# A change to a kernel

A Trainium2 kernel in raw Bass. Each change is traced through the code before it is run; then its result is given, and at the end why.

## The inputs

From the reference program:

~~~python
D_MODEL = 1024
BATCH = 1
SEQ = 128
DEPTH = 1
DEC_BATCH = 1
DEC_SEQ = 512
PAST_LEN = 128
GRID_W = 64
N_HEADS = 8
QK_DIM = 64
V_DIM = 2 * QK_DIM
QK_COLS = N_HEADS * 2 * QK_DIM
V_COLS = N_HEADS * V_DIM
AXIS_DIM = QK_DIM // 2
ROPE_BASE = 10000.0
CONV_W = D_MODEL
CONV_K = 3
N_GROUPS = 4
EXPERTS_PER_GROUP = 4
N_EXPERTS = N_GROUPS * EXPERTS_PER_GROUP
TOP_K = 2
D_EXPERT = 512
Q_BLOCK = 128
IN_COLS = 3 * CONV_W + 2 * QK_COLS + V_COLS + 2 * D_MODEL
EPS = 1e-6
kernel_name = "hybrid_diffusion_conv_diffattn_hmoe_step"
_drawn_inputs = setup_inputs
def setup_inputs(seed: int = 0) -> dict:
    key = jax.random.key(seed)
    ks = jax.random.split(key, 32)
    f32 = jnp.float32
    def nrm(k, shape, scale=1.0):
        return jax.random.normal(k, shape, f32) * scale
    d = D_MODEL
    return {
        "x_prompt": nrm(ks[0], (BATCH, SEQ, d)),
        "x_sample": nrm(ks[1], (DEC_BATCH, DEC_SEQ, d)),
        "cache_k": nrm(ks[2], (DEC_BATCH, DEPTH, PAST_LEN, N_HEADS, 2, QK_DIM)),
        "cache_v": nrm(ks[3], (DEC_BATCH, DEPTH, PAST_LEN, N_HEADS, V_DIM)),
        "c": nrm(ks[4], (DEC_BATCH, d)),
        "c_ctx": nrm(ks[5], (d,)),
        "w_ada": nrm(ks[6], (DEPTH, d, 6 * d), d ** -0.5),
        "b_ada": nrm(ks[7], (DEPTH, 6 * d), 0.02),
        "norm1_g": 1.0 + nrm(ks[8], (DEPTH, d), 0.02),
        "w_in": nrm(ks[9], (DEPTH, d, IN_COLS), d ** -0.5),
        "conv_w": nrm(ks[10], (DEPTH, CONV_K, CONV_W), CONV_K ** -0.5),
        "w_conv_out": nrm(ks[11], (DEPTH, CONV_W, d), CONV_W ** -0.5),
        "q_norm_g": 1.0 + nrm(ks[12], (DEPTH, QK_DIM), 0.02),
        "k_norm_g": 1.0 + nrm(ks[13], (DEPTH, QK_DIM), 0.02),
        "lambda_q1": nrm(ks[14], (DEPTH, QK_DIM), 0.1),
        "lambda_k1": nrm(ks[15], (DEPTH, QK_DIM), 0.1),
        "lambda_q2": nrm(ks[16], (DEPTH, QK_DIM), 0.1),
        "lambda_k2": nrm(ks[17], (DEPTH, QK_DIM), 0.1),
        "subln_g": 1.0 + nrm(ks[18], (DEPTH, V_DIM), 0.02),
        "w_attn_out": nrm(ks[19], (DEPTH, V_COLS, d), V_COLS ** -0.5),
        "w_o": nrm(ks[20], (DEPTH, d, d), d ** -0.5),
        "norm2_g": 1.0 + nrm(ks[21], (DEPTH, d), 0.02),
        "w_grp": nrm(ks[22], (DEPTH, d, N_GROUPS), d ** -0.5),
        "b_grp": nrm(ks[23], (DEPTH, N_GROUPS), 0.01),
        "w_exp": nrm(ks[24], (DEPTH, d, N_EXPERTS), d ** -0.5),
        "b_exp": nrm(ks[25], (DEPTH, N_EXPERTS), 0.01),
        "w1": nrm(ks[26], (DEPTH, N_EXPERTS, d, D_EXPERT), d ** -0.5),
        "w3": nrm(ks[27], (DEPTH, N_EXPERTS, d, D_EXPERT), d ** -0.5),
        "w2": nrm(ks[28], (DEPTH, N_EXPERTS, D_EXPERT, d), D_EXPERT ** -0.5),
    }
def setup_inputs(seed=0):
    import zlib
    import numpy as np
    out = dict(_drawn_inputs(seed))
    spreads = {}
    factors = {'q_norm_g': 6.288,
     'k_norm_g': 2.826,
     'lambda_q1': 8.0,
     'lambda_q2': 4.457,
     'lambda_k2': 3.253,
     'subln_g': 13.319,
     'b_grp': 15.51,
     'b_exp': 14.283,
     'cache_k': 8.0,
     'cache_v': 8.0,
     'norm2_g': 3.943}
    for name, (base, spread) in spreads.items():
        noise = np.random.default_rng([zlib.crc32(name.encode()), seed]).standard_normal(out[name].shape)
        drawn = base * np.exp(spread * noise) if base else spread * noise
        out[name] = __import__('jax').numpy.asarray(drawn.astype(out[name].dtype))
    for name, factor in factors.items():
        out[name] = (out[name] * factor).astype(out[name].dtype)
    return out
~~~

## The kernel

This version passes the check below. Parts that the changes do not touch are left out, as marked.

~~~python
import math
from contextlib import ExitStack
import numpy as np
import concourse.bass as bass
from concourse import mybir
P = 128
D = 1024
N_LAT = 512
N_CTX = 128
T = N_LAT + N_CTX
NT = T // P
CTX = NT - 1
KT = D // P
HEADS = 8
QK = 64
# ... lines 16 to 20 left out
EXPERTS = 16
EGROUPS = 4
FF = 512
SLOTS = 128
SLOT_BITS = 7
CHUNKS = T // SLOTS
CH = 4096
PAIR_ROWS = 1024
PAIRS_ALL = 2 * PAIR_ROWS
# ... lines 30 to 41 left out
ROWS = sum(n for _, n in ROW.values())
# ... lines 43 to 52 left out
def psum_jobs():
# ... lines 54 to 86 left out
    last = NT - 1
    jobs += [("rank", last - 1, "dve"), ("x2T", 2 * last + 1, "act"), ("logitT", last, "act"), ("route", last, "dve"), ("rank", last, "dve")]
    return jobs + [("count", 0, "dve")]
JOBS = psum_jobs()
INDEX = {(kind, n): j for j, (kind, n, _) in enumerate(JOBS)}
EMPTIED = []
_count = {"dve": 0, "act": 0}
for _, _, _who in JOBS:
    _count[_who] += 1
    EMPTIED.append((_who, _count[_who]))
# ... lines 97 to 102 stand in the diff
    if kind == "ada":
        return INDEX[name]
    if kind == "o":
        return INDEX[("wo", 2 * NT - 2 + n)]
    if kind in ("conv", "attn"):
        return INDEX[({"conv": "cv", "attn": "at"}[kind], 4 * n + 3)]
# ... lines 109 to 114 left out
def build(nc, io):
    f32, i32, u32 = mybir.dt.float32, mybir.dt.int32, mybir.dt.uint32
    ALU, ACT, AX = mybir.AluOpType, mybir.ActivationFunctionType, mybir.AxisListType.X
    mult, add, sub = ALU.mult, ALU.add, ALU.subtract
    with ExitStack() as ctx:
        def sb(name, cols, dt=f32, rows=P):
            return ctx.enter_context(nc.sbuf_tensor(name, [rows, cols], dt))
        def sem(name):
            return ctx.enter_context(nc.semaphore(name))
        ring = sb("weight_ring", W_SLOTS * CH)
        x_sb = sb("x", NT * D)
        cols = sb("cols", COLS)
        rows = sb("rows", ROWS)
        mod = sb("mod", 96)
        rwts = sb("router_weights", KT * 20)
        ident = sb("ident", P)
# ... lines 131 to 137 stand in the diff
        chunk_of = sb("chunk_of", 2 * NT, u32)
        ropeC = sb("ropeC", 2 * 4 * 64)
        ropeS = sb("ropeS", 2 * 4 * 64)
        eps = sb("eps", 1)
        neglam = sb("neglam", 8)
        qkstat = sb("qkstat", 2 * 16)
        sm = sb("softmax_stats", 4 * 8)
        ostat = sb("ostat", 2 * NT * HEADS)
# ... lines 146 to 156 stand in the diff
        pair_vals = sb("pair_values", 2 * NT)
        meta = sb("expert_counts", 48, i32)
        arena = sb("arena", 10240 + 17408)
        Z = 10240
        def at(off, n, rows_=P):
            return arena[0:rows_, off:off + n]
        hT = at(0, KT * T).rearrange("p (k t) -> p k t", k=KT)
        o_tok = at(5120, NT * D).rearrange("p (i n) -> p i n", i=NT)
        qT = at(Z, 2560).rearrange("p (h t) -> p h t", h=GROUP_HEADS)
        kT = at(Z + 2560, 3072).rearrange("p (h t) -> p h t", h=GROUP_HEADS)
        v_sb = at(Z + 5632, 3072).rearrange("p (i n) -> p i n", i=NT + 1)
# ... lines 168 to 173 stand in the diff
        kc = at(Z + 16896, 512)
        ropet = at(Z + 8704, 512)
        xn = at(5120, NT * D).rearrange("p (i n) -> p i n", i=NT)
        rowpackT = at(Z, P, 64)
        oT = at(Z, KT * T).rearrange("p (k t) -> p k t", k=KT)
        uT = at(Z + 5120, KT * T).rearrange("p (k t) -> p k t", k=KT)
        mixT = at(5120, KT * T).rearrange("p (k t) -> p k t", k=KT)
        PADW = T + 4
# ... lines 182 to 190 left out
        h2 = at(Z + 5120, NT * D).rearrange("p (i n) -> p i n", i=NT)
        x2T = at(Z, KT * T).rearrange("p (i k t) -> p i k t", i=NT, k=KT)
# ... lines 193 to 196 left out
        g_less, g_exp = at(Z + 15352, 4 * NT), at(Z + 15372, 4 * NT)
        e_less, e_exp = at(Z + 15392, NT), at(Z + 15397, NT)
        sums = at(Z + 15402, 2 * NT)
# ... lines 200 to 207 stand in the diff
        hh = at(Z + 512, 512)
        hhT = at(Z + 1024, 512).rearrange("p (k s) -> p k s", k=4)
        acc_lat = [at(Z + 1536 + 1024 * b, 1024) for b in range(2)]
        acc_ctx = [at(Z + 8192 + 1024 * b, 1024) for b in range(2)]
        gated = at(Z + 7168, 1024)
        gate2 = at(Z + 5120, 2048).rearrange("p (v n) -> p v n", v=2)
        slot = [ring[:, CH * s:CH * (s + 1)] for s in range(W_SLOTS)]
        gu_slot = [slot[2], slot[3], slot[0], slot[1]]
# ... lines 216 to 227 stand in the diff
            return w[:, 512 * n:512 * (n + 1)].rearrange("(k p) n -> p k n", p=P)
        def up_src(w, e):
            return w[e].rearrange("(k p) n -> p k n", p=P)
        def down_src(e):
            return io["w2"][e].rearrange("(k p) n -> p k n", p=P)
# ... lines 233 to 238 left out
        s_emptied = {"dve": sem("emptied_by_dve"), "act": sem("emptied_by_act")}
        s_pool, s_dve, s_act = sem("pool_steps"), sem("dve_steps"), sem("act_steps")
        s_const = sem("constants_made")
# ... lines 242 to 257 left out
        s_x2ss, s_x2sum, s_x2sd, s_h2, s_h2out = sem("x2_squares"), sem("x2_sums"), sem("x2_sqrt"), sem("h2_ready"), sem("h2_stored")
# ... lines 259 to 261 left out
        s_slot = sem("slot_tokens_ready")
        s_xg = [sem(f"tokens_gathered{b}") for b in range(XG)]
        s_T, s_xgT, s_gu, s_sg, s_hh, s_HT, s_hhT, s_d = (sem(n) for n in (
# ... lines 265 to 273 stand in the diff
        s_ofx, s_ofw, s_ofy, s_ofst = sem("more_tokens_gathered"), sem("more_weights_loaded"), sem("more_rows_put"), sem("more_rows_confirmed")
        s_outx = sem("x2_stored")
        block = ctx.enter_context(nc.Block())
        def emptied(eng, j):
            who, count = EMPTIED[j]
            eng.wait_ge(s_emptied[who], count)
        def job_done(eng, kind, n):
            eng.wait_ge(s_job, INDEX[(kind, n)] + 1)
        def job_psum(kind, n):
            return pair[INDEX[(kind, n)] % PAIRS]
        def more_chunks(eng, body):
            eng.wait_ge(s_meta, 1)
            total = eng.value_load(meta[0:1, 32:33], min_val=0, max_val=EXPERTS * CHUNKS)
            with eng.If(total > 0):
                with eng.Fori(0, EXPERTS) as e:
                    count = eng.value_load(meta[0:1, bass.ds(e, 1)], min_val=0, max_val=T)
                    base = eng.value_load(meta[0:1, bass.ds(e + 16, 1)], min_val=0, max_val=EXPERTS * CHUNKS)
                    with eng.Fori(1, CHUNKS) as c:
                        with eng.If(count > c * SLOTS):
                            body(e, c, base + c - 1)
        @block.sync
        def _(sp):
            sp.dma_start(cols[:, :], io["cols"]).then_inc(s_cols, 16)
            sp.dma_start(rows[:, :], io["rows"].to_broadcast([P, ROWS])).then_inc(s_rows, 16)
            def load_chunk(n):
                if n >= W_SLOTS:
                    sp.wait_ge(s_job, last_use(CHUNK_LIST[n - W_SLOTS]) + 1)
                sp.dma_start(slot[n % W_SLOTS].rearrange("p (k n) -> p k n", k=KT), chunk_src(CHUNK_LIST[n])).then_inc(s_w[n % W_SLOTS], 16)
            load_chunk(0)
            sp.dma_start(x_sb[:, 0:4 * D].rearrange("p (i n) -> p i n", i=4), io["x_sample"].rearrange("(i p) n -> p i n", p=P)).then_inc(s_x, 16)
            sp.dma_start(x_sb[:, 4 * D:], io["x_prompt"]).then_inc(s_x, 16)
            for n in range(1, 4):
                load_chunk(n)
            sp.dma_start(ropet, io["rope"]).then_inc(s_rope, 16)
            sp.dma_start(rwts[:, :], io["w_route"]).then_inc(s_rwts, 16)
            for n in range(4, 24):
                load_chunk(n)
            sp.wait_ge(s_rowsT, 1)
            sp.dma_start(rows_dram, rowpackT[:, :]).then_inc(s_rowsout, 16)
            sp.wait_ge(s_rowsout, 16)
            for n in range(24, 30):
                load_chunk(n)
            def mod_row(dst, r):
                return sp.dma_start(dst, rows_dram[8 * r:8 * (r + 1), :].rearrange("a b -> (a b)").unsqueeze(0).to_broadcast([P, D]))
            emptied(sp, INDEX[("cb", KT - 1)])
# ... lines 319 to 322 left out
            job_done(sp, "at", KT - 1)
            for s in range(2):
                for v in range(2):
                    mod_row(mod2[:, s, v, :], 2 * (s + 1) + v).then_inc(s_m2rows, 16)
            def load_gate_up(e, b):
                for j, w in enumerate((io["w1"], io["w3"])):
# ... lines 329 to 357 stand in the diff
                    sp.dma_start(gu_slot[j].rearrange("p (k n) -> p k n", k=KT), up_src(w, e)).then_inc(s_ofw, 16)
                sp.dma_start(down[0].rearrange("p (k n) -> p k n", k=4), down_src(e)).then_inc(s_ofw, 16)
            more_chunks(sp, more)
            job = sp.value_load(meta[0:1, 32:33], min_val=0, max_val=EXPERTS * CHUNKS)
            sp.wait_ge(s_outx, 16 * NT)
            sp.wait_ge(s_put, 32 * EXPERTS)
            with sp.If(job > 0):
                sp.wait_ge(s_ofst, job)
                sp.sem_inc(s_ofst, 1)
            sp.wait_ge(s_nk, 16 * GROUPS)
            sp.wait_ge(s_nv, 16 * GROUPS)
        @block.gpsimd
        def _(pool):
            steps = [0]
            def link(ins):
                steps[0] += 1
                ins.then_inc(s_pool, 1)
                pool.wait_ge(s_pool, steps[0])
            nc.gpsimd.memset(ones[:, :], 1.0).then_inc(s_const, 1)
            link(nc.gpsimd.memset(ident[:, :], 0.0))
            nc.gpsimd.affine_select(out=ident[:, :], in_=ident[:, :], compare_op=ALU.not_equal, fill=1.0, base=0,
                                    pattern=[[-1, P]], channel_multiplier=1).then_inc(s_const, 1)
# ... lines 380 to 387 stand in the diff
                which, i = divmod(zz, NT)
                b = z % 2
                if zz == 0:
# ... lines 391 to 393 left out
                    pool.dma_start(kc, io["cache_k"][:, GW * g:GW * (g + 1)]).then_inc(s_kc[g], 16)
                    pool.dma_start(v_sb[:, 4, :], io["cache_v"][:, GW * g:GW * (g + 1)]).then_inc(s_vc[g], 16)
                pool.wait_ge(s_zn, z + 1)
                if z >= 2:
                    job_done(pool, "qkT", z - 2)
                if z == 11:
                    pool.wait_ge(s_nk, 16)
                if i == CTX:
# ... lines 402 to 404 left out
                    if which == 1:
                        pool.wait_ge(s_zr, z + 1)
                        pool.dma_start(io["new_k"][:, GW * g:GW * (g + 1)], qk_r[b]).then_inc(s_nk, 16)
                    continue
                src = qk_n[b].rearrange("p (s x a f) -> p s x a f", s=8, x=2, a=2)
                dst = qk_r[b].rearrange("p (s x a f) -> p s x a f", s=8, x=2, a=2)
                sin = ropeS[:, 256 * which + 64 * i:256 * which + 64 * (i + 1)].rearrange("p (x a f) -> p x a f", x=2, a=2)
                nc.gpsimd.tensor_tensor(dst[:, :, :, 0, :], src[:, :, :, 1, :], sin[:, :, 0, :].unsqueeze(1).to_broadcast([P, 8, 2, 16]), mult)
                link(nc.gpsimd.tensor_tensor(dst[:, :, :, 1, :], src[:, :, :, 0, :], sin[:, :, 1, :].unsqueeze(1).to_broadcast([P, 8, 2, 16]), mult))
                pool.wait_ge(s_m1, z + 1 - (z // 5))
# ... lines 415 to 423 stand in the diff
                nc.gpsimd.indirect_dma_start(acc_ctx[b], None, io["y_prompt"], bass.IndirectOffsetOnAxis(ap=ctx_, axis=0),
                                             bounds_check=N_CTX - 1, oob_is_err=False).then_inc(signal, 16)
            def put_lat(b, lat, signal):
                nc.gpsimd.indirect_dma_start(io["y_sample"], bass.IndirectOffsetOnAxis(ap=lat, axis=0), acc_lat[b], None,
                                             bounds_check=N_LAT - 1, oob_is_err=False).then_inc(signal, 16)
            def put_ctx(b, ctx_, signal):
                nc.gpsimd.indirect_dma_start(io["y_prompt"], bass.IndirectOffsetOnAxis(ap=ctx_, axis=0), acc_ctx[b], None,
# ... lines 431 to 471 stand in the diff
                put_lat(0, idxc[:, 2:3], s_ofy)
                put_ctx(0, idxc[:, 3:4], s_ofy)
# ... lines 474 to 477 left out
        def _(act):
            A = nc.scalar.activation
            def evict(kind, n, out, in_, func=ACT.Copy):
                job_done(act, kind, n)
                return A(out, in_, func).then_inc(s_emptied["act"], 1)
            def ada_copy(n):
                if n >= 2:
                    job_done(act, "adaT", n - 2)
                evict("ada", n, ada_rows[n % 2][:, :], job_psum("ada", n)[0:2, 0:512])
# ... lines 487 to 489 left out
            for i in range(NT):
                A(xn[:, i, :], x_sb[:, D * i:D * (i + 1)], ACT.Square, accum_out=stat[:, i:i + 1]).then_inc(s_xss, 1)
            act.wait_ge(s_xss, NT)
            act.wait_ge(s_const, 4)
            A(stat[:, NT:2 * NT], stat[:, 0:NT], ACT.Sqrt, bias=eps[:, :], scale=1.0 / D).then_inc(s_xsd, 1)
            act.wait_ge(s_xrs, 1)
            for i in range(NT):
                A(xn[:, i, :], x_sb[:, D * i:D * (i + 1)], ACT.Copy, scale=stat[:, 2 * NT + i:2 * NT + i + 1]).then_inc(s_xn, 1)
# ... lines 498 to 500 left out
            for k in range(1, KT, 2):
# ... lines 502 to 505 left out
                last.then_inc(s_emptied["act"], 1)
            act.wait_ge(s_lamx, 1)
            A(neglam[:, 2:4], neglam[:, 0:2], ACT.Exp).then_inc(s_lame, 1)
            def qk_stats(z):
# ... lines 510 to 513 left out
                A(qk_s[b], job_psum("qk", z)[:, 0:512], ACT.Square).then_inc(s_sq, 1)
                act.wait_ge(s_ss, z + 1)
                A(qkstat[:, 16 * b + 8:16 * b + 16], qkstat[:, 16 * b:16 * b + 8], ACT.Sqrt, bias=eps[:, :], scale=1.0 / QK).then_inc(s_sd, 1)
            def qkT_copy(z):
# ... lines 518 to 520 left out
                if which == 0:
                    dst = qT[:, :, P * i:P * (i + 1)]
                else:
                    off = P * i if i < CTX else KEYS
                    dst = kT[:, :, off:off + P]
                evict("qkT", z, dst, src)
            for g in range(GROUPS):
# ... lines 528 to 544 left out
                act.dma_start(io["new_v"][:, GW * g:GW * (g + 1)], v_sb[:, 5, :]).then_inc(s_nv, 16)
                def probs_T(n):
# ... lines 547 to 551 left out
                    A(aT[n % 2][:, 0:w], psum[:, 3072:3072 + w], ACT.Copy).then_inc(s_aT, 1)
# ... lines 553 to 570 left out
            act.wait_ge(s_emptied["act"], EMPTIED[INDEX[("rowsT", 0)]][1])
# ... lines 572 to 580 left out
            for j in range(2 * NT):
                i, half = divmod(j, 2)
                job_done(act, "oT", j)
                A(oT[:, 4 * half:4 * half + 4, P * i:P * (i + 1)], job_psum("oT", j)[:, 0:512].rearrange("p (h t) -> p h t", h=4),
                  ACT.Copy, scale=rowpack[:, 0:1]).then_inc(s_emptied["act"], 1)
            for n in range(KT):
                if n >= 1:
                    emptied(act, INDEX[("cv", n - 1)])
                evict("gc", n, t_gc, job_psum("gc", n)[:, 0:T], ACT.Sigmoid)
                if n >= 1:
                    emptied(act, INDEX[("at", n - 1)])
                evict("ga", n, t_ga, job_psum("ga", n)[:, 0:T], ACT.Sigmoid)
            for j in range(2 * NT):
                i, half = divmod(j, 2)
                act.wait_ge(s_x2, j + 1)
                A(h2[:, i, 512 * half:512 * (half + 1)], x_sb[:, D * i + 512 * half:D * i + 512 * (half + 1)], ACT.Square,
                  accum_out=stat[:, j:j + 1]).then_inc(s_x2ss, 1)
                evict("x2T", j, x2T[:, i, 4 * half:4 * half + 4, :], job_psum("x2T", j)[:, 0:512].rearrange("p (k t) -> p k t", k=4))
                if half:
                    act.wait_ge(s_x2sum, i + 1)
                    A(stat[:, 3 * NT + i:3 * NT + i + 1], stat[:, 2 * NT + i:2 * NT + i + 1], ACT.Sqrt, bias=eps[:, :],
                      scale=1.0 / D).then_inc(s_x2sd, 1)
                    evict("logitT", i, logitT[i % 2], job_psum("logitT", i)[0:20, 0:P])
            act.wait_ge(s_h2, NT)
            act.dma_start(h2_dram[P * CTX:P * NT, :], h2[:, CTX, :]).then_inc(s_h2out, 16)
# ... lines 606 to 616 stand in the diff
            def gate(k):
                act.wait_ge(s_gu, k + 1)
                A(sg, psum[:, 1024:1536], ACT.Silu).then_inc(s_sg, 1)
            def hidden_T(k):
                act.wait_ge(s_HT, k + 1)
                A(hhT.rearrange("p k s -> p (k s)"), psum[:, 2048:2560], ACT.Copy).then_inc(s_hhT, 1)
            tokens_T(0)
            gate(0)
            tokens_T(1)
            hidden_T(0)
            with act.Fori(1, EXPERTS - 1) as e:
                gate(e)
                tokens_T(e + 1)
# ... lines 630 to 632 left out
            def more(e, c, k):
                tokens_T(k + EXPERTS)
# ... lines 635 to 638 left out
        def _(dve):
            V = nc.vector
            steps = [0]
            def link(ins):
                steps[0] += 1
                ins.then_inc(s_dve, 1)
                dve.wait_ge(s_dve, steps[0])
            V.memset(eps[:, :], EPS).then_inc(s_const, 1)
            dve.wait_ge(s_xsd, 1)
            V.reciprocal(stat[:, 2 * NT:3 * NT], stat[:, NT:2 * NT]).then_inc(s_xrs, 1)
            def ada_copy(n):
                job_done(dve, "adaT", n)
                V.tensor_tensor(mod[:, 8 * n:8 * n + 8].rearrange("p (n v) -> p n v", v=2),
                                job_psum("adaT", n)[:, 0:8].rearrange("p (n v) -> p n v", v=2),
                                col("b_ada")[:, 4 * n:4 * n + 4].unsqueeze(2).to_broadcast([P, 4, 2]), add).then_inc(s_emptied["dve"], 1)
# ... lines 654 to 659 left out
            for k in range(0, KT, 2):
# ... lines 661 to 664 left out
                last.then_inc(s_emptied["dve"], 1)
# ... lines 666 to 668 left out
            V.reduce_sum(neglam[:, 0:2], qk_s[0][:, 0:128].rearrange("p (a n) -> p a n", a=2), axis=AX).then_inc(s_lamx, 1)
# ... lines 670 to 686 left out
            def qk_norm(z):
# ... lines 688 to 692 left out
                V.reduce_sum(ss, qk_s[b].rearrange("p (s d) -> p s d", d=QK), axis=AX).then_inc(s_ss, 1)
# ... lines 694 to 699 left out
                ins.then_inc(s_emptied["dve"], 1)
# ... lines 701 to 707 left out
            for g in range(GROUPS):
# ... lines 709 to 728 left out
                for m in range(items + 3):
# ... lines 730 to 732 left out
                    if m < items:
# ... lines 734 to 739 left out
                        V.reduce_max(st[:, 0:2], S2, axis=AX, negate=True).then_inc(s_max, 1)
# ... lines 741 to 758 left out
            V.tensor_tensor(r_bias.rearrange("p (v n) -> p v n", v=2), job_psum("rbias", 0)[:, 0:40].rearrange("p (v n) -> p v n", v=2),
                            row("b_route").unsqueeze(1).to_broadcast([P, 2, 20]), add).then_inc(s_emptied["dve"], 1)
# ... lines 761 to 784 left out
            for n in range(KT):
# ... lines 786 to 790 left out
                V.tensor_tensor(t_m[b][:, N_LAT + 3:T + 3], ps[:, N_LAT:T], t_cc[b][:, N_LAT:T], mult).then_inc(s_emptied["dve"], 1)
# ... lines 792 to 798 left out
                V.tensor_tensor(uT[:, n, N_LAT:T], ps[:, N_LAT:T], t_cv[b][:, N_LAT + 2:T + 2], mult).then_inc(s_emptied["dve"], 1)
            for n in range(KT):
                emptied(dve, INDEX[("gc", n)])
                job_done(dve, "cv", n)
                V.tensor_tensor(mixT[:, n, :], job_psum("cv", n)[:, 0:T], t_gc, mult).then_inc(s_emptied["dve"], 1)
# ... lines 804 to 807 left out
                V.tensor_tensor(t_at, job_psum("at", n)[:, 0:T], t_ga, mult).then_inc(s_emptied["dve"], 1)
# ... lines 809 to 815 left out
            def residual(j):
# ... lines 817 to 820 left out
                V.tensor_tensor(t_wo, job_psum("wo", j)[:, 0:512], gate1[:, int(i == CTX), 512 * n:512 * (n + 1)],
                                mult).then_inc(s_emptied["dve"], 1)
# ... lines 823 to 837 left out
            def h2_shifted(i):
                V.tensor_tensor(h2[:, i, :], h2[:, i, :], mod2[:, 1, int(i == CTX), :], add).then_inc(s_h2, 1)
# ... lines 840 to 845 left out
            def tile_ranks(i):
                return rt[i][:, 64:66]
            def tile_places(i):
                return rt[i][:, 66:68]
            def choose(i):
# ... lines 851 to 856 left out
                V.scalar_tensor_tensor(out=logit, in0=job_psum("route", i)[:, 0:20], scalar=rstd(i), in1=r_bias[:, 20 * v:20 * (v + 1)],
                                       op0=mult, op1=add).then_inc(s_emptied["dve"], 1)
# ... lines 859 to 880 left out
                link(V.reduce_sum(tile_places(i), rt[i][:, 68:100].rearrange("p (j e) -> p j e", j=2), axis=AX))
                last = V.tensor_tensor(e_less[:, i:i + 1], m2, m1, sub)
                if i == CTX:
                    last.then_inc(s_rexp_in, 1)
            def places(i):
                job_done(dve, "rank", i)
                work = rt[i][:, 68:100].rearrange("p (j e) -> p j e", j=2)
                V.tensor_tensor(work, tile_masks(i), job_psum("rank", i)[:, 0:16].unsqueeze(1).to_broadcast([P, 2, 16]),
                                mult).then_inc(s_emptied["dve"], 1)
                emptied(dve, INDEX[("rank", i)])
                link(V.reduce_sum(tile_ranks(i), work, axis=AX))
                mine = chunk_of[:, 2 * i:2 * i + 2]
                link(V.tensor_copy(mine, tile_ranks(i)))
                link(V.tensor_scalar(mine, mine, SLOT_BITS, None, ALU.logical_shift_right))
                V.scalar_tensor_tensor(out=tile_places(i), in0=mine, scalar=1.0, in1=tile_places(i), op0=mult, op1=add)
                link(V.scalar_tensor_tensor(out=tile_ranks(i), in0=mine, scalar=-float(SLOTS), in1=tile_ranks(i), op0=mult, op1=add))
# ... lines 897 to 903 stand in the diff
            for j in range(1, 2 * NT):
                residual(j - 1)
# ... lines 906 to 919 left out
            places(NT - 1)
            dve.wait_ge(s_table, NT)
# ... lines 922 to 927 stand in the diff
            V.tensor_scalar(is_ctx[:, :], idx[:, :], float(N_LAT), None, ALU.is_ge).then_inc(s_rows_of, 1)
            dve.wait_ge(s_rexp, 1)
            gsum, whole = sums[:, 0:NT], sums[:, NT:2 * NT]
# ... lines 931 to 939 stand in the diff
                link(V.scalar_tensor_tensor(out=over, in0=counts, scalar=float(SLOTS * c), in1=over, op0=ALU.is_gt, op1=add))
            V.memset(scan, 0.0)
            link(V.memset(scan2, 0.0))
# ... lines 943 to 947 left out
            link(V.tensor_copy(meta[:, 0:16], counts))
            link(V.tensor_copy(meta[:, 16:32], a[:, 15:31]))
            V.tensor_copy(meta[:, 32:33], a[:, 31:32]).then_inc(s_meta, 1)
# ... lines 951 to 959 stand in the diff
                                       op1=add).then_inc(s_gate, 1)
            def add_rows(k, b, landed=None):
                dve.wait_ge(s_gate, k + 1)
                for half in range(2):
                    dve.wait_ge(s_d, k * 2 + (half + 1))
                    part = gated[:, 512 * half:512 * (half + 1)]
                    V.tensor_tensor(part, psum[:, 2560 + 512 * half:3072 + 512 * half], part, mult).then_inc(s_prod, 1)
                    dve.wait_ge(s_prod, k * 2 + (half + 1))
                    if landed is not None:
                        dve.wait_ge(s_acc, landed)
                    rows_ = acc_lat[b][:, 512 * half:512 * (half + 1)]
                    last = V.tensor_tensor(rows_, rows_, part, add)
# ... lines 972 to 986 stand in the diff
            more_chunks(dve, more)
        @block.tensor
        def _(pe):
            mm, tr = nc.tensor.matmul, nc.tensor.transpose
            def open_job(kind, n):
                j = INDEX[(kind, n)]
                if j >= PAIRS:
                    emptied(pe, j - PAIRS)
                return pair[j % PAIRS]
# ... lines 996 to 999 left out
            pe.wait_ge(s_const, 4)
            pe.wait_ge(s_siluc, 1)
            sc = silu_c[:, :].rearrange("p (k v) -> p k v", v=2)
            def ada(n):
                ps = open_job("ada", n)
                w = chunk(("ada", n))
                for k in range(KT):
                    last = mm(ps[0:2, 0:512], sc[:, k, :], w[:, k, :], start=(k == 0), stop=(k == KT - 1))
# ... lines 1008 to 1107 left out
            mm(ps[:, 0:40], ones[:, :], r_part, start=True, stop=True).then_inc(s_job, 1)
# ... lines 1109 to 1139 left out
            def x2_T(j):
# ... lines 1141 to 1143 left out
                for t in range(4):
                    lo = D * i + 512 * half + P * t
                    last = tr(ps[:, P * t:P * (t + 1)], x_sb[:, lo:lo + P], ident[:, :])
                last.then_inc(s_job, 1)
            def logit_T(i):
                ps = open_job("logitT", i)
                for half in range(2):
                    emptied(pe, INDEX[("x2T", 2 * i + half)])
                    for k in range(4 * half, 4 * half + 4):
                        last = mm(ps[0:20, 0:P], rw_fold[:, int(i == CTX), k, :], x2T[:, i, k, :], start=(k == 0), stop=(k == KT - 1))
# ... lines 1154 to 1158 left out
            def rank(i):
                ps = open_job("rank", i)
                pe.wait_ge(s_mask, i + 1)
                last = mm(ps[:, 0:16], tri[:, :], rt[i][:, 32:48], start=True, stop=(i == 0))
                if i:
                    last = mm(ps[:, 0:16], ones[:, :], rt[i - 1][:, 48:64], start=False, stop=True)
                last.then_inc(s_job, 1)
# ... lines 1166 to 1172 stand in the diff
                emptied(pe, INDEX[("at", n)])
            for j in range(2 * NT):
                ps = open_job("wo", j)
# ... lines 1176 to 1194 left out
            mm(ps[:, 0:16], ones[:, :], rt[NT - 1][:, 48:64], start=True, stop=True).then_inc(s_job, 1)
            emptied(pe, INDEX[("count", 0)])
            def tokens_T(k, gathered, value, b):
                pe.wait_ge(gathered, value)
                for t in range(KT):
                    last = tr(psum[:, P * t:P * (t + 1)], xg[b][:, P * t:P * (t + 1)], ident[:, :])
                last.then_inc(s_T, 1)
            def gate_up(k, loaded, value, b):
                pe.wait_ge(s_xgT, k + 1)
                pe.wait_ge(loaded, value)
                for j in range(2):
                    w = gu_slot[2 * b + j].rearrange("p (k n) -> p k n", k=KT)
                    for t in range(KT):
                        last = mm(psum[:, 1024 + 512 * j:1536 + 512 * j], xgT[:, t, :], w[:, t, :], start=(t == 0), stop=(t == KT - 1))
                last.then_inc(s_gu, 1)
            def hidden_T(k):
                pe.wait_ge(s_hh, k + 1)
                for t in range(4):
                    last = tr(psum[:, 2048 + P * t:2048 + P * (t + 1)], hh[:, P * t:P * (t + 1)], ident[:, :])
                last.then_inc(s_HT, 1)
            def down_proj(k, loaded, value, b, first=False):
# ... lines 1216 to 1220 left out
                w = down[b].rearrange("p (k n) -> p k n", k=4)
                for half in range(2):
                    for t in range(4):
                        last = mm(psum[:, 2560 + 512 * half:3072 + 512 * half], hhT[:, t, :], w[:, t, 512 * half:512 * (half + 1)],
# ... lines 1225 to 1230 stand in the diff
            gate_up(1, s_wgu[1], 32, 1)
            tokens_T(2, s_xg[2], 16, 2)
            down_proj(0, s_wd[0], 16, 0, first=True)
            hidden_T(1)
            gate_up(2, s_wgu[0], 64, 0)
            tokens_T(3, s_xg[3], 16, 3)
            down_proj(1, s_wd[1], 16, 1)
            hidden_T(2)
            with pe.Fori(0, 3) as it:
                for j in range(4):
                    e, b = 4 * it + 3 + j, (1 + j) % 2
                    gate_up(e, s_wgu[b], it * 64 + 32 * ((3 + j) // 2 + 1), b)
                    tokens_T(e + 1, s_xg[j], it * 16 + 32, j)
                    down_proj(e - 1, s_wd[1 - b], it * 32 + 16 * ((2 + j) // 2 + 1), 1 - b)
                    hidden_T(e)
            gate_up(15, s_wgu[1], 32 * 8, 1)
            down_proj(14, s_wd[0], 16 * 8, 0)
# ... lines 1248 to 1254 stand in the diff
            more_chunks(pe, more)
def rope_tables():
    grid_w, axis = 64, QK // 2
    tok = np.arange(N_LAT)
    pos = np.stack([tok // grid_w, tok % grid_w], axis=1).astype(np.float32)
    inv = (1.0 / (np.float32(10000.0) ** (np.arange(0, axis, 2, dtype=np.float32) / np.float32(axis)))).astype(np.float32)
# ... lines 1261 to 1264 left out
def kernel(**inputs):
# ... lines 1266 to 1269 left out
    def by_partition(a):
        return a.reshape(-1, P).T
    cT = np.stack([by_partition(x["c"][0]), by_partition(x["c_ctx"])], axis=2).reshape(P, 16)
# ... lines 1273 to 1276 left out
    rows = np.concatenate([x["q_norm_g"][0], x["k_norm_g"][0], x["lambda_q1"][0], x["lambda_k1"][0], x["lambda_q2"][0], x["lambda_k2"][0],
# ... lines 1278 to 1285 left out
    f32, u32 = mybir.dt.float32, mybir.dt.uint32
    io = {name: nc.dram_tensor("in_" + name, a.shape, f32, kind="ExternalInput").ap() for name, a in arrays.items()}
    outs = {"y_prompt": (N_CTX, D), "y_sample": (N_LAT, D), "new_k": (P, D), "new_v": (P, D)}
    for name, shape in outs.items():
        io[name] = nc.dram_tensor(name, shape, f32, kind="ExternalOutput").ap()
    for name, shape, dt in (("rows_scratch", (64, P), f32), ("h2_scratch", (T, D), f32), ("y_scratch", (PAIRS_ALL, D), f32),
                            ("table_scratch", (SLOTS, EXPERTS * CHUNKS), u32)):
        io[name] = nc.dram_tensor(name, shape, dt, kind="Internal").ap()
# ... lines 1294 to 1297 left out
~~~

## The check

Each version is built for the chip and then run in the instruction-level simulator with its race detector on. The run must end, and the outputs must be finite and agree with the reference within bounds. A version can fail by a data race, a semaphore race, a deadlock, NaN or inf, wrong values, a read of memory that it has not written, or a refusal by the build. The simulator fills memory that was never written with NaN and refuses most reads of bytes that still belong to an earlier tile. The race detector takes semaphore waits and drains, with what follows from them, as order. Queue order serves between TensorE's matmuls and transposes, except in the row-tile case below; on another engine it does not order a compute instruction's write after an earlier compute instruction's read, whatever the distance. It also counts as data races, when nothing orders them, two engines on one PSUM bank and 32-partition quadrant, reads included; two matmuls from different row tiles of one tiling mode into one bank and quadrant; and two Pool instructions in which different Q7 cores both read or both write the same 16 partitions, the cores being counted from each operand's start partition. A wait on an engine's compute instruction covers its earlier compute instructions. Most reads of SBUF or PSUM bytes last written under another tensor's name are refused, padding included.

## Change 1, to the kernel above

~~~diff
--- before.py
+++ after.py
@@ -97,6 +97,7 @@
 CHUNK_LIST = weight_chunks()
 CHUNK = {name: n for n, name in enumerate(CHUNK_LIST)}
 PAIRS = 4
+ORDER = list(range(EXPERTS))
 XG = 4
 def last_use(name):
     kind, n = name
@@ -131,7 +132,6 @@
         ones = sb("ones", P)
         tri = sb("tri", P)
         silu_c = sb("silu_c", 16)
-        ada_rows = [sb(f"ada_rows{b}", 512, rows=2) for b in range(2)]
         a1 = sb("scale1_g", 16)
         rowpack = sb("rowpack", 64)
         stat = sb("stat", 5 * NT)
@@ -146,11 +146,12 @@
         ramp = sb("ramp", P, u32)
         idx = sb("slot_tokens", EXPERTS * CHUNKS, u32)
         idxp = sb("slot_pairs", EXPERTS * CHUNKS, u32)
-        idx_lat = ramp[:, 0:EXPERTS * CHUNKS]
+        idx_lat = sb("slot_rows_lat", EXPERTS * CHUNKS, u32)
+        ramp80 = ramp[:, 0:EXPERTS * CHUNKS]
         idx_ctx = sb("slot_rows_ctx", EXPERTS * CHUNKS, u32)
         is_ctx = ropeC[:, 0:EXPERTS * CHUNKS]
-        w_slot = ropeC[:, 128:128 + EXPERTS + 1]
-        ctx_now = ropeC[:, 160:161]
+        w_slot = ropeC[:, 80:80 + EXPERTS * CHUNKS]
+        ctx_now, w_now = ropeC[:, 160:161], ropeC[:, 161:162]
         idxc = sb("slot_now", 4, u32)
         unused = sb("unused", 3)
         comb = sb("pair_weights", 2 * NT)
@@ -168,6 +169,7 @@
         prob = [at(Z + 8704 + 1280 * b, 1280).rearrange("p (c k) -> p c k", c=2) for b in range(2)]
         amix = [at(Z + 11264 + 640 * b, 640) for b in range(2)]
         aT = [at(Z + 12544 + 640 * b, 640) for b in range(2)]
+        ada_rows = [at(Z + 9984 + 512 * b, 512, 2) for b in range(2)]
         qk_n = [at(Z + 13824 + 512 * b, 512) for b in range(2)]
         qk_s = [at(Z + 14848 + 512 * b, 512) for b in range(2)]
         qk_r = [at(Z + 15872 + 512 * b, 512) for b in range(2)]
@@ -200,8 +202,9 @@
         logitT = [at(Z + 15424 + P * b, P, 20) for b in range(2)]
         counts, over, scan, scan2 = at(Z + 15680, 16), at(Z + 15696, 16), at(Z + 15712, 32), at(Z + 15744, 32)
         down = [at(5120, CH), at(Z + 10240, CH)]
-        slot_hot = [at(4096 + 512 * b, 2 * SLOTS).rearrange("p (j s) -> p j s", j=2) for b in range(2)]
-        pair_hot = [at(4352 + 512 * b, 2 * EXPERTS * CHUNKS).rearrange("p (j e) -> p j e", j=2) for b in range(2)]
+        hots = sb("slot_one_hots", (NT - 2) * 2 * SLOTS)
+        slot_hot = [t.rearrange("p (j s) -> p j s", j=2) for t in [hots[:, 2 * SLOTS * i:2 * SLOTS * (i + 1)] for i in range(NT - 2)] + [ropeS[:, 0:2 * SLOTS], ropeS[:, 2 * SLOTS:4 * SLOTS]]]
+        pair_hot = [at(Z + 15776 + 160 * b, 2 * EXPERTS * CHUNKS).rearrange("p (j e) -> p j e", j=2) for b in range(2)]
         xg = [at(1024 * b, 1024) for b in range(XG)]
         xgT = at(4096, 1024).rearrange("p (k s) -> p k s", k=KT)
         sg = at(Z, 512)
@@ -216,12 +219,12 @@
         psum = ctx.enter_context(nc.psum_tensor("psum", [P, 4096], f32))
         pair = [psum[:, 1024 * j:1024 * (j + 1)] for j in range(PAIRS)]
         table_psum = pair[PAIRS - 1][:, 512:512 + EXPERTS * CHUNKS]
+        weight_psum = pair[PAIRS - 2][:, 512:512 + EXPERTS * CHUNKS]
         def col(name):
             return cols[:, COL[name][0]:COL[name][0] + COL[name][1]]
         def row(name):
             return rows[:, ROW[name][0]:ROW[name][0] + ROW[name][1]]
         rows_dram, h2_dram = io["rows_scratch"], io["h2_scratch"]
-        w_dram = nc.dram_tensor("w_scratch", (PAIRS_ALL, 1), f32, kind="Internal").ap()
         def chunk_src(name):
             kind, n = name
             w = {"ada": io["w_ada"], "in": io["w_in"], "conv": io["w_conv_out"], "attn": io["w_attn_out"], "o": io["w_o"]}[kind]
@@ -265,9 +268,8 @@
             "xg_transposed", "xgT_copied", "gate_up_done", "silu_done", "hidden_ready", "hidden_transposed", "hiddenT_copied", "down_done"))
         s_gate, s_prod = sem("slot_gates_ready"), sem("y_gated")
         s_ylat, s_y = sem("lat_rows_added"), sem("ctx_rows_added")
-        s_wfill = sem("pair_weights_filled")
-        s_comb, s_wout, s_rows_of = sem("pair_weights_ready"), sem("pair_weights_stored"), sem("slot_rows_ready")
-        s_ws = [sem(f"slot_weights_gathered{b}") for b in range(XG)]
+        s_whot, s_wtable, s_wslot = sem("weight_rows_ready"), sem("weights_summed"), sem("slot_weights_ready")
+        s_rows_of = sem("slot_rows_ready")
         s_acc, s_put = sem("rows_gathered"), sem("rows_put_back")
         s_wgu = [sem(f"gate_up_loaded{b}") for b in range(2)]
         s_wd = [sem(f"down_loaded{b}") for b in range(2)]
@@ -329,29 +331,29 @@
                     sp.dma_start(gu_slot[2 * b + j].rearrange("p (k n) -> p k n", k=KT), up_src(w, e)).then_inc(s_wgu[b], 16)
             def load_down(e, b):
                 sp.dma_start(down[b].rearrange("p (k n) -> p k n", k=4), down_src(e)).then_inc(s_wd[b], 16)
-            load_gate_up(0, 0)
-            for i in range(NT):
+            load_gate_up(ORDER[0], 0)
+            for i in range(NT - 1):
                 sp.wait_ge(s_x2, 2 * i + 2)
-                dst = io["y_prompt"] if i == CTX else io["y_sample"][P * i:P * (i + 1), :]
-                sp.dma_start(dst, x_sb[:, D * i:D * (i + 1)]).then_inc(s_outx, 16)
-                if i < CTX:
-                    sp.wait_ge(s_h2, i + 1)
-                    sp.dma_start(h2_dram[P * i:P * (i + 1), :], h2[:, i, :]).then_inc(s_h2out, 16)
+                sp.dma_start(io["y_sample"][P * i:P * (i + 1), :], x_sb[:, D * i:D * (i + 1)]).then_inc(s_outx, 16)
+                sp.wait_ge(s_h2, i + 1)
+                sp.dma_start(h2_dram[P * i:P * (i + 1), :], h2[:, i, :]).then_inc(s_h2out, 16)
             job_done(sp, "wo", 2 * NT - 1)
-            load_gate_up(1, 1)
+            load_gate_up(ORDER[1], 1)
             sp.wait_ge(s_xg[0], 16)
-            load_down(0, 0)
+            sp.dma_start(io["y_prompt"], x_sb[:, D * CTX:D * NT]).then_inc(s_outx, 16)
+            load_down(ORDER[0], 0)
             emptied(sp, INDEX[("wo", 2 * NT - 1)])
-            load_down(1, 1)
+            load_down(ORDER[1], 1)
             sp.wait_ge(s_h2out, 16 * NT)
             for v in range(2):
                 mod_row(gate2[:, v, :], 6 + v).then_inc(s_g2rows, 16)
-            with sp.Fori(0, (EXPERTS - 2) // 2) as it:
-                for b in range(2):
-                    sp.wait_ge(s_gu, 2 * it + b + 1)
-                    load_gate_up(2 * it + b + 2, b)
-                    sp.wait_ge(s_d, 4 * it + 2 * b + 2)
-                    load_down(2 * it + b + 2, b)
+            for k in range(1, EXPERTS):
+                if k + 1 < EXPERTS:
+                    sp.wait_ge(s_gu, k)
+                    load_gate_up(ORDER[k + 1], (k + 1) % 2)
+                if 2 <= k:
+                    sp.wait_ge(s_d, 2 * k - 2)
+                    load_down(ORDER[k], k % 2)
             def more(e, c, k):
                 sp.wait_ge(s_d, k * 2 + 2 * EXPERTS)
                 for j, w in enumerate((io["w1"], io["w3"])):
@@ -380,8 +382,6 @@
             link(nc.gpsimd.memset(tri[:, :], 0.0))
             nc.gpsimd.affine_select(out=tri[:, :], in_=tri[:, :], compare_op=ALU.is_ge, fill=1.0, base=0,
                                     pattern=[[-1, P]], channel_multiplier=1).then_inc(s_const, 1)
-            pool.wait_ge(s_const, 1)
-            pool.dma_start(w_dram.rearrange("(p n) o -> p (n o)", p=P), ones[:, 0:PAIRS_ALL // P]).then_inc(s_wfill, 16)
             nc.gpsimd.iota(ramp[:, :], pattern=[[1, P]], base=0, channel_multiplier=0).then_inc(s_ramp, 1)
             for z in range(2 * NT * GROUPS):
                 g, zz = divmod(z, 2 * NT)
@@ -415,9 +415,6 @@
                 nc.gpsimd.tensor_tensor(qk_r[b], qk_r[b], qk_s[b], add).then_inc(s_zr, 1)
             def gather(b, index, signal):
                 nc.gpsimd.indirect_dma_start(xg[b], None, h2_dram, bass.IndirectOffsetOnAxis(ap=index, axis=0)).then_inc(signal, 16)
-            def gather_weight(column, index, signal):
-                nc.gpsimd.indirect_dma_start(w_slot[:, column:column + 1], None, w_dram, bass.IndirectOffsetOnAxis(ap=index, axis=0),
-                                             bounds_check=PAIRS_ALL - 1, oob_is_err=False).then_inc(signal, 16)
             def take_rows(b, lat, ctx_, signal):
                 nc.gpsimd.indirect_dma_start(acc_lat[b], None, io["y_sample"], bass.IndirectOffsetOnAxis(ap=lat, axis=0),
                                              bounds_check=N_LAT - 1, oob_is_err=False).then_inc(signal, 16)
@@ -431,41 +428,37 @@
                                              bounds_check=N_CTX - 1, oob_is_err=False).then_inc(signal, 16)
             pool.wait_ge(s_slot, 1)
             pool.wait_ge(s_h2out, 16 * NT)
-            for e in range(XG):
-                gather(e, idx[:, e * CHUNKS:e * CHUNKS + 1], s_xg[e])
-            pool.wait_ge(s_wout, 32)
-            for e in range(XG):
-                gather_weight(e, idxp[:, e * CHUNKS:e * CHUNKS + 1], s_ws[e])
+            def column(k):
+                return slice(ORDER[k] * CHUNKS, ORDER[k] * CHUNKS + 1)
+            for k in range(XG):
+                gather(k, idx[:, column(k)], s_xg[k])
             pool.wait_ge(s_rows_of, 1)
             pool.wait_ge(s_outx, 16 * NT)
-            for e in range(EXPERTS):
-                lat, ctx_ = idx_lat[:, e * CHUNKS:e * CHUNKS + 1], idx_ctx[:, e * CHUNKS:e * CHUNKS + 1]
-                if e:
-                    pool.wait_ge(s_put, 32 * e)
-                take_rows(e % 2, lat, ctx_, s_acc)
-                if e + XG < EXPERTS:
-                    pool.wait_ge(s_T, e + 1)
-                    gather(e % XG, idx[:, (e + XG) * CHUNKS:(e + XG) * CHUNKS + 1], s_xg[e % XG])
-                pool.wait_ge(s_ylat, e + 1)
-                put_lat(e % 2, lat, s_put)
-                pool.wait_ge(s_y, e + 1)
-                put_ctx(e % 2, ctx_, s_put)
-                if e + XG < EXPERTS:
-                    gather_weight(e + XG, idxp[:, (e + XG) * CHUNKS:(e + XG) * CHUNKS + 1], s_ws[e % XG])
+            for k in range(EXPERTS):
+                lat, ctx_ = idx_lat[:, column(k)], idx_ctx[:, column(k)]
+                if k:
+                    pool.wait_ge(s_put, 32 * k)
+                take_rows(k % 2, lat, ctx_, s_acc)
+                if k + XG < EXPERTS:
+                    pool.wait_ge(s_T, k + 1)
+                    gather(k % XG, idx[:, column(k + XG)], s_xg[k % XG])
+                pool.wait_ge(s_ylat, k + 1)
+                put_lat(k % 2, lat, s_put)
+                pool.wait_ge(s_y, k + 1)
+                put_ctx(k % 2, ctx_, s_put)
             copies = steps[0]
             def more(e, c, k):
                 pool.wait_ge(s_T, k + EXPERTS)
                 pool.wait_ge(s_put, 32 * EXPERTS)
                 now = bass.ds(e * CHUNKS + c, 1)
                 nc.gpsimd.tensor_copy(idxc[:, 0:1], idx[:, now])
-                nc.gpsimd.tensor_copy(idxc[:, 1:2], idxp[:, now])
+                nc.gpsimd.tensor_copy(w_now, w_slot[:, now])
                 nc.gpsimd.tensor_copy(idxc[:, 2:3], idx_lat[:, now])
                 nc.gpsimd.tensor_copy(idxc[:, 3:4], idx_ctx[:, now])
                 nc.gpsimd.tensor_copy(ctx_now[:, 0:1], is_ctx[:, now]).then_inc(s_pool, 1)
                 pool.wait_ge(s_pool, k + (copies + 1))
                 nc.gpsimd.tensor_tensor(unused[:, 0:1], ones[:, 0:1], ones[:, 0:1], mult)
                 gather(0, idxc[:, 0:1], s_ofx)
-                gather_weight(EXPERTS, idxc[:, 1:2], s_ofx)
                 take_rows(0, idxc[:, 2:3], idxc[:, 3:4], s_ofx)
                 pool.wait_ge(s_y, k + EXPERTS + 1)
                 nc.gpsimd.tensor_tensor(unused[:, 1:2], ones[:, 0:1], ones[:, 0:1], mult)
@@ -606,11 +599,6 @@
             act.wait_ge(s_rexp_in, 1)
             A(g_exp, g_less, ACT.Exp)
             A(e_exp, e_less, ACT.Exp).then_inc(s_rexp, 1)
-            act.wait_ge(s_comb, 1)
-            act.wait_ge(s_wfill, 16)
-            for j in range(2):
-                act.dma_start(w_dram[PAIR_ROWS * j:PAIR_ROWS * j + T, :].rearrange("(i p) o -> p (i o)", p=P),
-                              comb[:, NT * j:NT * (j + 1)], allow_slow_non_contiguous=True).then_inc(s_wout, 16)
             def tokens_T(k):
                 act.wait_ge(s_T, k + 1)
                 A(xgT.rearrange("p k s -> p (k s)"), psum[:, 0:1024], ACT.Copy).then_inc(s_xgT, 1)
@@ -897,7 +885,7 @@
                 if i >= 2:
                     dve.wait_ge(s_table, i - 1)
                 for j in range(2):
-                    V.tensor_scalar(slot_hot[i % 2][:, j, :], ramp[:, 0:SLOTS], tile_ranks(i)[:, j:j + 1], None, ALU.is_equal)
+                    V.tensor_scalar(slot_hot[i][:, j, :], ramp[:, 0:SLOTS], tile_ranks(i)[:, j:j + 1], None, ALU.is_equal)
                     last = V.tensor_scalar(pair_hot[i % 2][:, j, :], ramp[:, 0:EXPERTS * CHUNKS], tile_places(i)[:, j:j + 1],
                                            pair_vals[:, NT * j + i:NT * j + i + 1], ALU.is_equal, mult)
                 last.then_inc(s_hot, 1)
@@ -922,6 +910,8 @@
             V.tensor_scalar(idxp[:, :], table_psum, float(PAIRS_ALL), None, add).then_inc(s_pairs, 1)
             dve.wait_ge(s_pairs, 1)
             V.tensor_scalar(idx[:, :], idxp[:, :], PAIR_ROWS - 1, None, ALU.bitwise_and).then_inc(s_slot, 1)
+            job_done(dve, "count", 0)
+            V.tensor_copy(counts, job_psum("count", 0)[:, 0:16]).then_inc(s_emptied["dve"], 1)
             link(V.tensor_scalar(idx_lat[:, :], idxp[:, :], PAIRS_ALL + PAIR_ROWS - 1, None, ALU.bitwise_and))
             V.tensor_scalar(idx_ctx[:, :], idx_lat[:, :], N_LAT, None, ALU.bitwise_xor)
             dve.wait_ge(s_slot, 1)
@@ -931,9 +921,16 @@
             link(V.reduce_sum(gsum, g_exp.rearrange("p (i n) -> p i n", i=NT), axis=AX))
             link(V.scalar_tensor_tensor(out=whole, in0=e_exp, scalar=1.0, in1=gsum, op0=add, op1=mult))
             link(V.reciprocal(comb[:, 0:NT], whole))
-            V.tensor_tensor(comb[:, NT:2 * NT], comb[:, 0:NT], e_exp, mult).then_inc(s_comb, 1)
-            job_done(dve, "count", 0)
-            V.tensor_copy(counts, job_psum("count", 0)[:, 0:16]).then_inc(s_emptied["dve"], 1)
+            link(V.tensor_tensor(comb[:, NT:2 * NT], comb[:, 0:NT], e_exp, mult))
+            for i in range(NT):
+                if i >= 2:
+                    dve.wait_ge(s_wtable, i - 1)
+                for j in range(2):
+                    last = V.tensor_scalar(pair_hot[i % 2][:, j, :], ramp80, tile_places(i)[:, j:j + 1],
+                                           comb[:, NT * j + i:NT * j + i + 1], ALU.is_equal, mult)
+                last.then_inc(s_whot, 1)
+            dve.wait_ge(s_wtable, NT)
+            V.tensor_copy(w_slot, weight_psum).then_inc(s_wslot, 1)
             emptied(dve, INDEX[("count", 0)])
             link(V.tensor_scalar(over, counts, float(SLOTS), None, ALU.is_gt))
             for c in range(2, CHUNKS):
@@ -951,9 +948,10 @@
             dve.wait_ge(s_g2rows, 32)
             link(V.tensor_tensor(gate2[:, 1, :], gate2[:, 1, :], gate2[:, 0, :], sub))
             dve.wait_ge(s_rows_of, 1)
-            def hidden(k, column):
+            dve.wait_ge(s_wslot, 1)
+            def hidden(k, weight):
                 dve.wait_ge(s_sg, k + 1)
-                V.scalar_tensor_tensor(out=hh, in0=psum[:, 1536:2048], scalar=w_slot[:, column:column + 1], in1=sg,
+                V.scalar_tensor_tensor(out=hh, in0=psum[:, 1536:2048], scalar=weight, in1=sg,
                                        op0=mult, op1=mult).then_inc(s_hh, 1)
             def slot_gates(flag):
                 V.scalar_tensor_tensor(out=gated, in0=gate2[:, 1, :], scalar=flag, in1=gate2[:, 0, :], op0=mult,
@@ -972,15 +970,15 @@
                 last.then_inc(s_ylat, 1)
                 V.tensor_tensor(acc_ctx[b], acc_ctx[b], gated, add).then_inc(s_y, 1)
             for e in range(EXPERTS):
-                dve.wait_ge(s_ws[e % XG], 16 * (e // XG + 1))
-                hidden(e, e)
+                chosen = slice(ORDER[e] * CHUNKS, ORDER[e] * CHUNKS + 1)
+                hidden(e, w_slot[:, chosen])
                 if e:
                     add_rows(e - 1, (e - 1) % 2, 32 * e)
                     dve.wait_ge(s_y, e)
-                slot_gates(is_ctx[:, e * CHUNKS:e * CHUNKS + 1])
+                slot_gates(is_ctx[:, chosen])
             add_rows(EXPERTS - 1, (EXPERTS - 1) % 2, 32 * EXPERTS)
             def more(e, c, k):
-                hidden(k + EXPERTS, EXPERTS)
+                hidden(k + EXPERTS, w_now)
                 dve.wait_ge(s_y, k + EXPERTS)
                 slot_gates(ctx_now[:, 0:1])
                 add_rows(k + EXPERTS, 0)
@@ -1166,7 +1164,7 @@
             def table(i):
                 pe.wait_ge(s_hot, i + 1)
                 for j in range(2):
-                    last = mm(table_psum, slot_hot[i % 2][:, j, :], pair_hot[i % 2][:, j, :], start=(i == 0 and j == 0),
+                    last = mm(table_psum, slot_hot[i][:, j, :], pair_hot[i % 2][:, j, :], start=(i == 0 and j == 0),
                               stop=(i == NT - 1 and j == 1))
                 last.then_inc(s_table, 1)
             for n in range(KT):
@@ -1225,6 +1223,12 @@
                                   start=(t == 0), stop=(t == 3))
                     last.then_inc(s_d, 1)
             tokens_T(0, s_xg[0], 16, 0)
+            for i in range(NT):
+                pe.wait_ge(s_whot, i + 1)
+                for j in range(2):
+                    last = mm(weight_psum, slot_hot[i][:, j, :], pair_hot[i % 2][:, j, :], start=(i == 0 and j == 0),
+                              stop=(i == NT - 1 and j == 1))
+                last.then_inc(s_wtable, 1)
             gate_up(0, s_wgu[0], 32, 0)
             tokens_T(1, s_xg[1], 16, 1)
             hidden_T(0)
@@ -1248,7 +1252,7 @@
             hidden_T(15)
             down_proj(15, s_wd[1], 16 * 8, 1)
             def more(e, c, k):
-                tokens_T(k + EXPERTS, s_ofx, (k + 1) * 64, 0)
+                tokens_T(k + EXPERTS, s_ofx, (k + 1) * 48, 0)
                 gate_up(k + EXPERTS, s_ofw, (k + 1) * 48, 0)
                 hidden_T(k + EXPERTS)
                 down_proj(k + EXPERTS, None, 0, 0)
~~~

### Trace

1. The hunks, in order.
- `ORDER` is the identity list over 16 experts.
- `ada_rows` moves from its own tensors to arena Z+9984..Z+11008, two rows.
- `idx_lat` gets its own tensor and `ramp80` names the ramp. `w_slot` becomes ropeC 80..160 and `w_now` becomes ropeC 161.
- `hots` (768 columns) and ropeS hold five `slot_hot` tiles. `pair_hot` moves to Z+15776..Z+16096.
- `weight_psum` is added at pair[2] columns 512..592. `w_dram`, `s_ws`, `s_comb`, `s_wout` and `s_wfill` go; `s_whot`, `s_wtable` and `s_wslot` arrive.
- Sync: the y_prompt store moves after `s_xg[0]`, and the load loop is unrolled.
- Pool: the weight gathers go. ACT: the weight stores go.
- DVE: the count eviction moves earlier, and a weight one-hot loop and a copy are added.
- PE: ten matmuls are added after `tokens_T(0)`, and the overflow wait becomes 48 per chunk.

2. Sizes. `CHUNKS` is 640/128 = 5, so a table has 80 columns. ropeC holds is_ctx 0..80, w_slot 80..160, ctx_now 160 and w_now 161, with no overlap. Named tensors lose 1024 columns and gain 768 + 80, so SBUF use shrinks. `slot_hot` has three slices of `hots` plus two halves of the 512-column ropeS: five entries for i = 0..4.

3. Does `pair_hot` land on live bytes? `scan2` ends at Z+15776, exactly where `pair_hot[0]` starts, and `pair_hot[1]` ends at Z+16096. `qk_r[0]` at Z+15872 belongs to attention. The printed buffers of the expert loop end at `down[1]`, Z+14336. The names on lines 193 to 196 are left out, so nothing there can be charged or cleared.

4. `ada_rows` covers `prob[1]` (Z+9984..Z+11264). `ropet` ends at Z+9216 and `xn` ends at Z, so neither meets it. Could an ada copy run while `prob[1]` is live? The call sites of `ada_copy` are among left-out lines. What is printed is that adaT feeds `mod`, and that ACT reuses a buffer only after adaT n-2. No printed line places an ada job inside the attention item loop. This stays a residual risk.

5. Do the reused ropeS and `hots` stay intact until the second use? The table loop writes `slot_hot[i]` once for each i. The weight loop reads all five and nothing printed writes them between. Pool's rope reads of ropeS come long before and feed `s_zr` and attention. The old location 4096..5120 is `xgT`, which ACT fills after `tokens_T(0)`; the new location avoids that.

6. DVE weight loop. Before it, `dve.wait_ge(s_table, NT)` retires PE's first reads of `pair_hot`. The second half of `comb` is now under `link`, so the scalar read is ordered. The Trainium skill warns that a same-engine `[P,1]` result used as the next scalar is stale without a semaphore, and here one stands between. For i = 0 and 1 the buffers are free. For i = 2 the wait is `s_wtable` >= 1, so PE has finished i = 0. For i = 4 it is >= 3, so i = 2 is finished. `s_whot` sits on the last j and covers the earlier one. The final wait is 5.

7. Are `tile_places(i)` alive then? `rt[NT-1]` was already read by the count matmul with gathers into 0..4096 unordered against it. The `rt` address is left out; the gap Z+14336..15352 below `g_less` is outside `xg`, `acc_lat` and `down`. No printed write hits it.

8. PSUM. `weight_psum` is columns 2560..2640, bank 5. Tokens use banks 0 and 1, gate_up banks 2 and 3, hidden_T bank 4 and down_proj banks 5 and 6. Earlier wide jobs in pair[2] reached bank 5, but PE has passed `emptied(pe, INDEX[("count", 0)])` and the `at` evictions. Can `down_proj(0, first=True)` overwrite before DVE copies? PE first passes `hidden_T(0)`, which waits `s_hh` >= 1. DVE gives that only after `V.tensor_copy(w_slot, weight_psum)` and its `s_wslot` wait. The bank is safe for both data and collisions. One `start` opens the group, at i = 0 and j = 0, and only this group uses the bank, so the zero-region rule of the Trainium skill's PSUM page is met.

9. Deadlock around the new loop? PE waits `emptied count`, then `s_xg[0]` >= 16, then `s_whot` >= 1. DVE evicts count before any weight work, so PE is released. The gather needs `s_slot` (earlier on DVE) and `s_h2out` 80 (sync 64, ACT 16). ACT issues its exps before its own `tokens_T`, so `s_rexp` does not need PE's MoE work. No cycle appears. The count eviction is still the last DVE job, matching its count.

10. Sync. y_prompt now waits `s_xg[0]` >= 16, which implies all h2 tiles and therefore x2 tile 4. Pool's first four gathers do not wait on `s_outx`; the expert loop with `take_rows` behind them does, so no circle forms. Total `s_outx` is 4×16 + 16 = 80.

11. Unrolled loads. At k = 1: wait `s_gu` 1, load expert 2 to half 0. At k = 2: wait `s_gu` 2, load expert 3; then `s_d` 2, down 2. At k = 8: `s_gu` 8, expert 9; `s_d` 14, down 8. At k = 15: only `s_d` 28, down 15 to buffer 1, last used by expert 13. PE runs gate_up(1) before down_proj(0) and gate_up(3) before down_proj(2), each load being issued in time. Each half gets eight loads, so 256 and 128 match PE's final waits.

12. Pool main loop: only the weight gathers vanish, and the `s_xg` counts stay 16 per gather. In overflow, `s_ofx` receives gather 16 + two takes 32 = 48, matching `(k + 1) * 48`. `w_now` is copied before the `s_pool` increment that Pool waits on, and reaches DVE through gather, PE and ACT. Its source `w_slot` precedes `s_meta` on DVE. Its reuse follows the previous `s_y`. The `w_now` copy is an SBUF float32 copy, legal on Pool.

13. Values. A filled slot has one matching pair, so the matmul gives slot-by-column weights. An empty slot gets 0 where the fill gave 1. Its idxp is 2048, and 2048 & 3071 = 2048 is out of bounds for the lat put; xor 512 gives 2560, also out. Nothing is stored from it. `ramp` is no longer overwritten by `idx_lat`, so `ramp80` is valid in the second loop.

14. Weighing. The riskiest visible access is down_proj's reuse of bank 5 after DVE reads the weights, closed by `s_hh` in `hidden_T(0)`. Remaining doubt is in the left-out placement of ada jobs and of arena neighbours. The forecast is a pass.

Verdict before the run: it passes the check (chance of passing: 80 in 100).

### Result

The version passed the check.

## Why change 1 passed

A near version deadlocked:

~~~text
DeadlockException: Deadlock detected!
simulate(): machine quiescent with 22 timeline(s) still parked — deadlock:
  core 0 I-1578: parked on SemWait { wait: SyncWait { sync_type: semaphore, id: 181, ant_name: Some("xg_transposed"), wait_mode: sem_ge_imm, wait_value: Some(1), wait_reg: None }, receive_overhead_ns: 8 }
  core 0 I-163: parked on SemWait { wait: SyncWait { sync_type: semaphore, id: 183, ant_name: Some("gate_up_done"), wait_mode: sem_ge_imm, wait_value: Some(1), wait_reg: None }, receive_overhead_ns: 0 }
[cut]
~~~

From that version to this one:

~~~diff
--- before.py
+++ after.py
@@ -203,5 +203,6 @@
         counts, over, scan, scan2 = at(Z + 15680, 16), at(Z + 15696, 16), at(Z + 15712, 32), at(Z + 15744, 32)
         down = [at(5120, CH), at(Z + 10240, CH)]
-        slot_hot = [t.rearrange("p (j s) -> p j s", j=2) for t in [at(4096 + 256 * i, 2 * SLOTS) for i in range(NT - 1)] + [ropeS[:, 0:2 * SLOTS]]]
+        hots = sb("slot_one_hots", (NT - 2) * 2 * SLOTS)
+        slot_hot = [t.rearrange("p (j s) -> p j s", j=2) for t in [hots[:, 2 * SLOTS * i:2 * SLOTS * (i + 1)] for i in range(NT - 2)] + [ropeS[:, 0:2 * SLOTS], ropeS[:, 2 * SLOTS:4 * SLOTS]]]
         pair_hot = [at(Z + 15776 + 160 * b, 2 * EXPERTS * CHUNKS).rearrange("p (j e) -> p j e", j=2) for b in range(2)]
         xg = [at(1024 * b, 1024) for b in range(XG)]
@@ -910,4 +911,6 @@
             dve.wait_ge(s_pairs, 1)
             V.tensor_scalar(idx[:, :], idxp[:, :], PAIR_ROWS - 1, None, ALU.bitwise_and).then_inc(s_slot, 1)
+            job_done(dve, "count", 0)
+            V.tensor_copy(counts, job_psum("count", 0)[:, 0:16]).then_inc(s_emptied["dve"], 1)
             link(V.tensor_scalar(idx_lat[:, :], idxp[:, :], PAIRS_ALL + PAIR_ROWS - 1, None, ALU.bitwise_and))
             V.tensor_scalar(idx_ctx[:, :], idx_lat[:, :], N_LAT, None, ALU.bitwise_xor)
@@ -929,6 +932,4 @@
             dve.wait_ge(s_wtable, NT)
             V.tensor_copy(w_slot, weight_psum).then_inc(s_wslot, 1)
-            job_done(dve, "count", 0)
-            V.tensor_copy(counts, job_psum("count", 0)[:, 0:16]).then_inc(s_emptied["dve"], 1)
             emptied(dve, INDEX[("count", 0)])
             link(V.tensor_scalar(over, counts, float(SLOTS), None, ALU.is_gt))
@@ -1222,4 +1223,5 @@
                                   start=(t == 0), stop=(t == 3))
                     last.then_inc(s_d, 1)
+            tokens_T(0, s_xg[0], 16, 0)
             for i in range(NT):
                 pe.wait_ge(s_whot, i + 1)
@@ -1228,5 +1230,4 @@
                               stop=(i == NT - 1 and j == 1))
                 last.then_inc(s_wtable, 1)
-            tokens_T(0, s_xg[0], 16, 0)
             gate_up(0, s_wgu[0], 32, 0)
             tokens_T(1, s_xg[1], 16, 1)
~~~

The tightest place is the loop between PE and DVE. Before any weight matmul, PE stops at `emptied(pe, INDEX[("count", 0)])`. DVE's weight loop needs PE from `i = 2` on, through `dve.wait_ge(s_wtable, i - 1)`. The passing version evicts the count job right after the `s_slot` increment, ahead of that loop, so PE is released and can raise `s_wtable`.

In the near version that eviction came after `dve.wait_ge(s_wtable, NT)`. DVE could write one-hots for tiles 0 and 1, then needed `s_wtable` >= 1. PE needed the eviction before it could raise `s_wtable`. The code makes this cycle certain. The message shows two of the 22 parked timelines, both downstream: `xg_transposed` >= 1, raised by `tokens_T(0)`, and `gate_up_done` >= 1. Both come from PE code after the count wait; the PE and DVE entries are cut.

Moving `tokens_T(0)` ahead of the weight matmuls does not break the cycle, since it too follows the count wait. It does let ACT fill `xgT` at 4096..5120 while one-hots are still needed, which `hots` and ropeS avoid. No run of that earlier tokens order with the old buffers is shown.

The deciding rule, two engines each waiting for an increment behind the other's wait, comes from the code.

On a chip. No chip run of this version is shown, and a pass in the simulator leaves that open.

The trace in hindsight. The forecast was right, and step 9 decided it: "DVE evicts count before any weight work, so PE is released." Step 8 also closes bank 5 through `s_hh`, and step 5 names the `xgT` overlap that the new buffers avoid.

Step 13 is false at "gets 0 where the fill gave 1". An empty slot has idxp 2048, past the old gather's `bounds_check=PAIRS_ALL - 1` = 2047, so the fill was not fetched and `w_slot` kept its earlier content. The conclusion stands, because its row puts are out of bounds either way.

Steps 3, 4 and 7 rested on left-out lines, and step 7 guessed where `rt` lies. The pass settles their doubts for the simulator only.

To carry over. When a change adds a round trip between two engines behind an existing buffer-release wait, check that the release is issued before the releasing engine's first wait on the new round trip.
